# A change to a kernel

A Trainium2 kernel in raw Bass for eight cores. Each change is traced through the code before it is run; then its result is given, and at the end why.

## The reference

~~~python
import jax, jax.numpy as jnp
from jax import lax
import numpy as np
D_MODEL = 2048
BATCH = 16
SEQ = 2048
DEPTH = 1
DEC_BATCH = 32
DEC_SEQ = 32
PAST_LEN = 2048
CHUNK = 64
N_META = 16
MIX_WIDTH = D_MODEL
POOL_WIDTH = MIX_WIDTH // 2
CONV_WIDTH = MIX_WIDTH - POOL_WIDTH
POOL_WINDOWS = (2, 4, 8, 16)
POOL_GROUPS = len(POOL_WINDOWS)
POOL_GC = POOL_WIDTH // POOL_GROUPS
POOL_HIST = max(POOL_WINDOWS) - 1
CONV_HEADS = 8
CONV_K = 3
CONV_HIST = CONV_K - 1
IN_WIDTH = POOL_WIDTH + 3 * CONV_WIDTH
D_FF = 4 * D_MODEL
EPS = 1e-6
kernel_name = "hymba_pool_shortconv_stream_step"
def _rmsnorm(x, g):
    xf = x.astype(jnp.float32)
    r = lax.rsqrt(jnp.mean(xf * xf, axis=-1, keepdims=True) + EPS)
    return (xf * r * g.astype(jnp.float32)).astype(x.dtype)
def _pool_mixer(u, hist, hist_valid, w_pool, scale):
    B, L, C = u.shape
    ext = jnp.concatenate([hist.astype(u.dtype), u], axis=1)
    extf = ext.astype(jnp.float32)
    cs = jnp.concatenate([jnp.zeros((B, 1, C), jnp.float32), jnp.cumsum(extf, axis=1)], axis=1)
    valid = jnp.concatenate([jnp.full((POOL_HIST,), hist_valid, jnp.float32), jnp.ones((L,), jnp.float32)])
    cv = jnp.concatenate([jnp.zeros((1,), jnp.float32), jnp.cumsum(valid)])
    H1 = POOL_HIST + 1
    parts = []
    for g, w in enumerate(POOL_WINDOWS):
        sl = slice(g * POOL_GC, (g + 1) * POOL_GC)
        s = cs[:, H1:H1 + L, sl] - cs[:, H1 - w:H1 - w + L, sl]
        n = cv[H1:H1 + L] - cv[H1 - w:H1 - w + L]
        parts.append(s / n[None, :, None])
    mean = jnp.concatenate(parts, axis=-1)
    d = (mean - u.astype(jnp.float32)).astype(u.dtype).reshape(B, L, POOL_GROUPS, POOL_GC)
    y = jnp.einsum('blgc,gcd->blgd', d, w_pool).reshape(B, L, C) * scale
    return y, ext[:, -POOL_HIST:]
def _short_conv_mixer(bg, cg, v, hist, conv_w):
    z = cg * v
    L = z.shape[1]
    ext = jnp.concatenate([hist.astype(z.dtype), z], axis=1)
    out = ext[:, 0:L] * conv_w[0]
    for k in range(1, CONV_K):
        out = out + ext[:, k:k + L] * conv_w[k]
    return bg * out, ext[:, -CONV_HIST:]
def _layer(x, pool_hist, conv_hist, hist_valid, norm1_g, w_in, w_pool, pool_scale,
           conv_w, w_out, norm2_g, w_up, w_down):
    hn = _rmsnorm(x, norm1_g)
    proj = jnp.einsum('bld,de->ble', hn, w_in)
    u = proj[..., :POOL_WIDTH]
    bg = proj[..., POOL_WIDTH:POOL_WIDTH + CONV_WIDTH]
    cg = proj[..., POOL_WIDTH + CONV_WIDTH:POOL_WIDTH + 2 * CONV_WIDTH]
    v = proj[..., POOL_WIDTH + 2 * CONV_WIDTH:]
    y_pool, new_pool = _pool_mixer(u, pool_hist, hist_valid, w_pool, pool_scale)
    y_conv, new_conv = _short_conv_mixer(bg, cg, v, conv_hist, conv_w)
    mix = jnp.concatenate([y_pool, y_conv], axis=-1)
    x = x + jnp.einsum('ble,ed->bld', mix, w_out)
    hn2 = _rmsnorm(x, norm2_g)
    a = jax.nn.relu(jnp.einsum('bld,df->blf', hn2, w_up))
    x = x + jnp.einsum('blf,fd->bld', a * a, w_down)
    return x, new_pool, new_conv
def setup_inputs(seed: int = 0) -> dict:
    key = jax.random.key(seed)
    ks = jax.random.split(key, 16)
    f32 = jnp.float32
    x_prompt = jax.random.normal(ks[0], (BATCH, SEQ, D_MODEL), f32)
    x_sample = jax.random.normal(ks[1], (DEC_BATCH, DEC_SEQ, D_MODEL), f32)
    cache_pool = jax.random.normal(ks[2], (DEPTH, DEC_BATCH, POOL_HIST, POOL_WIDTH), f32)
    cache_conv = jax.random.normal(ks[3], (DEPTH, DEC_BATCH, CONV_HIST, CONV_WIDTH), f32)
    meta_tokens = jax.random.normal(ks[4], (N_META, D_MODEL), f32)
    norm1_g = 1.0 + 0.05 * jax.random.normal(ks[5], (DEPTH, D_MODEL), f32)
    w_in = jax.random.normal(ks[6], (DEPTH, D_MODEL, IN_WIDTH), f32) * D_MODEL ** -0.5
    w_pool = jax.random.normal(ks[7], (DEPTH, POOL_GROUPS, POOL_GC, POOL_GC), f32) * POOL_GC ** -0.5
    pool_scale = 1.0 + 0.1 * jax.random.normal(ks[8], (DEPTH, POOL_WIDTH), f32)
    conv_w = jax.random.normal(ks[9], (DEPTH, CONV_K, CONV_WIDTH), f32) * CONV_K ** -0.5
    w_out = jax.random.normal(ks[10], (DEPTH, MIX_WIDTH, D_MODEL), f32) * MIX_WIDTH ** -0.5
    norm2_g = 1.0 + 0.05 * jax.random.normal(ks[11], (DEPTH, D_MODEL), f32)
    w_up = jax.random.normal(ks[12], (DEPTH, D_MODEL, D_FF), f32) * D_MODEL ** -0.5
    w_down = jax.random.normal(ks[13], (DEPTH, D_FF, D_MODEL), f32) * D_FF ** -0.5
    final_g = 1.0 + 0.05 * jax.random.normal(ks[14], (D_MODEL,), f32)
    return {"x_prompt": x_prompt, "x_sample": x_sample, "cache_pool": cache_pool,
            "cache_conv": cache_conv, "meta_tokens": meta_tokens, "norm1_g": norm1_g,
            "w_in": w_in, "w_pool": w_pool, "pool_scale": pool_scale, "conv_w": conv_w,
            "w_out": w_out, "norm2_g": norm2_g, "w_up": w_up, "w_down": w_down,
            "final_g": final_g}
def reference(x_prompt, x_sample, cache_pool, cache_conv, meta_tokens, norm1_g, w_in, w_pool,
              pool_scale, conv_w, w_out, norm2_g, w_up, w_down, final_g):
    bp = x_prompt.shape[0]
    meta = jnp.broadcast_to(meta_tokens.astype(x_prompt.dtype)[None], (bp, N_META, x_prompt.shape[-1]))
    hp = jnp.concatenate([meta, x_prompt], axis=1)
    hs = x_sample
    zp_pool = jnp.zeros((bp, POOL_HIST, POOL_WIDTH), x_prompt.dtype)
    zp_conv = jnp.zeros((bp, CONV_HIST, CONV_WIDTH), x_prompt.dtype)
    sp_pool, sp_conv, ss_pool, ss_conv = [], [], [], []
    for l in range(DEPTH):
        hp, p_pool, p_conv = _layer(hp, zp_pool, zp_conv, 0.0, norm1_g[l], w_in[l], w_pool[l],
                                    pool_scale[l], conv_w[l], w_out[l], norm2_g[l], w_up[l], w_down[l])
        hs, s_pool, s_conv = _layer(hs, cache_pool[l], cache_conv[l], 1.0, norm1_g[l], w_in[l], w_pool[l],
                                    pool_scale[l], conv_w[l], w_out[l], norm2_g[l], w_up[l], w_down[l])
        sp_pool.append(p_pool)
        sp_conv.append(p_conv)
        ss_pool.append(s_pool)
        ss_conv.append(s_conv)
    y_prompt = _rmsnorm(hp, final_g)[:, N_META:]
    y_sample = _rmsnorm(hs, final_g)
    state_pool_prompt = jnp.stack(sp_pool, axis=0)
    state_conv_prompt = jnp.stack(sp_conv, axis=0)
    state_pool_sample = jnp.stack(ss_pool, axis=0)
    state_conv_sample = jnp.stack(ss_conv, axis=0)
    return (y_prompt, y_sample, state_pool_prompt, state_conv_prompt, state_pool_sample, state_conv_sample)
~~~

## The kernel

This version passes the check below. Parts that the changes do not touch are left out, as marked.

~~~python
import numpy as np
from contextlib import ExitStack
import concourse.bass as bass
import concourse.mybir as mybir
from concourse.bass_utils import run_bass_kernel_spmd
F32 = mybir.dt.float32
BF16 = mybir.dt.bfloat16
AF = mybir.ActivationFunctionType
ALU = mybir.AluOpType
P = 128
D = 2048
KC = D // P
EIN = 4096
DFF = 8192
SEQ = 2048
T = 512
NSL = 7
PCE = 2048
NPIECE = 272
EPS = 1e-6
POOL_W = (2, 4, 8, 16)
N_CORES = 8
class Res:
    __slots__ = ("name", "last_write", "reads")
    def __init__(self, name):
        self.name = name
        self.last_write = None
        self.reads = []
class Sched:
    ENGS = ("pe", "act", "dve", "pool", "sp")
    def __init__(self, nc):
        self.nc = nc
        self.ops = {e: [] for e in self.ENGS}
        self.prog = {}
        self._ctx = []
    def new_sem(self, name):
        cm = self.nc.semaphore(name)
        s = cm.__enter__()
        self._ctx.append(cm)
        return s
    def dma_sem(self, name):
        return [self.new_sem(name), 0]
    def close(self):
        for cm in reversed(self._ctx):
            cm.__exit__(None, None, None)
    def eng_sem(self, e):
        if e not in self.prog:
            self.prog[e] = [self.new_sem("prog_" + e), 0]
        return self.prog[e]
    def op(self, eng, fn, reads=(), writes=(), dma_sem=None, extra_waits=(), signal=True):
        waits = [w for w in extra_waits if w is not None]
        for r in reads:
            if r.last_write is not None:
                waits.append(r.last_write)
        for w in writes:
            if w.last_write is not None:
                waits.append(w.last_write)
            waits.extend(w.reads)
        if dma_sem is not None:
            dma_sem[1] += 16
            tok = (dma_sem[0], dma_sem[1])
            inc = (dma_sem[0], 16)
        elif signal:
            ps = self.eng_sem(eng)
            ps[1] += 1
            tok = (ps[0], ps[1])
            inc = (ps[0], 1)
        else:
            tok = None
            inc = None
        self.ops[eng].append((fn, waits, inc))
        if tok is not None:
            for r in reads:
                r.reads.append(tok)
            for w in writes:
                w.last_write = tok
                w.reads = []
        return tok
    def switch(self, old, new):
        top = {}
        for r in old:
            toks = list(r.reads)
            if r.last_write is not None:
                toks.append(r.last_write)
            for (s, v) in toks:
                if id(s) not in top or top[id(s)][1] < v:
                    top[id(s)] = (s, v)
        for r in new:
            r.last_write = None
            r.reads = list(top.values())
    def replay(self, eng, handle):
        waited = {}
        own = self.prog.get(eng, [None])[0]
        for fn, waits, inc in self.ops[eng]:
            need = {}
            for (s, v) in waits:
# ... lines 97 to 109 left out
def build_program():
    nc = bass.Bass("TRN2", target_bir_lowering=False, dynamic_dma_scratch_size=4096)
    def din(name, shape):
        return nc.dram_tensor(name, shape, F32, kind="ExternalInput").ap()
    def dout(name, shape):
        return nc.dram_tensor(name, shape, F32, kind="ExternalOutput").ap()
# ... lines 116 to 125 left out
    w_up = din("w_up", [32, 4, P, 1024])
    w_down = din("w_down", [16, 4, P, 2048])
# ... lines 128 to 133 left out
    wsc = nc.dram_tensor("wsc", [NPIECE, P, PCE], BF16, kind="Internal").ap()
    es = ExitStack()
    def sb(name, shape, dt):
        return es.enter_context(nc.sbuf_tensor(name, shape, dt))
# ... lines 138 to 141 left out
    W = sb("wbuf", [P, NSL, PCE], BF16)
# ... lines 143 to 160 left out
    ps = es.enter_context(nc.psum_tensor("ps", [P, 8, 512], F32))
# ... lines 162 to 176 left out
    xn1 = [hdb[:, 4, :], hdb[:, 5, :], hdb[:, 6, :], tpb[:, 4 * T:8 * T]]
# ... lines 178 to 182 left out
    def xT(h, c):
        return pl[:, 2 * h + c // 8, c % 8, :]
    def mixT(c):
        return pl[:, 4 + c // 8, c % 8, :]
    def dT(c):
        return pl[:, 6, c, :]
    def czb(jj):
        return scrA[:, jj * 516:(jj + 1) * 516]
    def accb(jj):
        return scrA[:, 2064 + jj * 512:2064 + (jj + 1) * 512]
    S = Sched(nc)
    op = S.op
    def rl(name, n):
        return [Res(name + str(i)) for i in range(n)]
# ... lines 197 to 201 left out
    Rst = rl("wst", 4)
# ... lines 203 to 221 left out
    FRONT_H = Rcz + Racc + Ruext + Rspq
    MLP_H = [r for a in Rhd for r in a]
    def RxT(h, c):
        return Rp[2 * h + c // 8][c % 8]
    def Rmix(c):
        return Rp[4 + c // 8][c % 8]
    def RxnA(b):
        return Rp[4 + b // 2][(b % 2) * 4:(b % 2) * 4 + 4]
    def RxnB(b):
        return Rt[2 * b:2 * b + 2]
# ... lines 232 to 234 left out
    Rxn1 = [Rhd[4], Rhd[5], Rhd[6], Rt[2:4]]
# ... lines 236 to 239 left out
    dstg = [S.dma_sem("dstg%d" % k) for k in range(4)]
# ... lines 241 to 249 left out
    def next_bank():
        b = ring["i"] % ring["n"]
        ring["i"] += 1
        return b
    def align_ring(m):
        if ring["n"] % m == 0:
            ring["i"] = (ring["i"] + m - 1) // m * m
    def mk_sub(kind, s_, r0, nrows, first, states, nseg=1, L=None, extra=None):
        srcs = [xp[s_, r0 + b * P:r0 + (b + 1) * P, :] for b in range(nrows // P)]
        dsts = [yp[s_, r0 + b * P:r0 + (b + 1) * P, :] for b in range(nrows // P)]
        if extra is not None:
            srcs.append(extra[0])
            dsts.append(extra[1])
        nblk_ = len(srcs)
        return dict(kind=kind, T=nblk_ * P, nblk=nblk_, nseg=nseg, L=(L or nblk_ * P), first=first,
                    xblk=srcs, yblk=dsts, states=states)
    subs = []
    for q in range(4):
        sts = [(True, 0, 15, spp[0]), (False, 0, 2, scp[0])] if q == 3 else []
        subs.append(mk_sub("p", 0, q * 512, 512, q == 0, sts))
    for q in range(5):
        subs.append(mk_sub("p", 1, q * 384, 384, q == 0, []))
    subs.append(mk_sub("m", 1, 1920, 128, False,
                       [(True, 45, 15, spp[1]), (True, 60, 60, sps), (False, 6, 2, scp[1]), (False, 8, 8, scs)],
                       nseg=8, L=32, extra=(xsm, ysm)))
    supers = [(subs[2 * i], subs[2 * i + 1]) for i in range(5)]
    UPH = (3, 5, 1, 4, 2, 6, 7)
    EARLY = {(0, 0): 0, (0, 1): 1, (1, 0): 2, (1, 1): 3}
    EARLY.update({(0, 2 + i): 4 + i for i in range(5)})
    EARLY.update({(1, 2 + i): 9 + i for i in range(5)})
    LAID = {v: 7 * g_ + i_ for (g_, i_), v in EARLY.items()}
    seq = []
    for si in range(len(supers)):
        for h in range(2):
            seq += [(si, "in", h, p) for p in range(32)]
            seq += [(si, "out", h, p) for p in range(16)]
        for hp in range(8):
            seq += [(si, "up", hp, k) for k in range(14)]
            seq += [(si, "dn", hp, j * 7 + ph) for j in range(2) for ph in range(7)]
    def sc_index(d):
        si, kind, a, b = d
        if kind == "in":
            return b
        if kind == "out":
            return 32 + b
        return 48 + a * 28 + (0 if kind == "up" else 14) + b
    uses = [0] * len(seq)
    left = [0] * len(seq)
    wst_ = {"issued": 0, "used": 0, "unit": 0}
    tasks = []
    def sub_ap(q, n=1):
        gi, half = divmod(q, 2)
        return W[:, gi % NSL, half * 1024:half * 1024 + n * 1024]
    def sub_res(q, n=1):
        gi, half = divmod(q, 2)
        return Rsub[2 * (gi % NSL) + half:2 * (gi % NSL) + half + n]
    def write_back(gi):
        k = gi % NSL
        i = sc_index(seq[gi])
        op("sp", lambda e: e.dma_start(out=wsc[i], in_=W[:, k, :]),
           reads=Rsub[2 * k:2 * k + 2], writes=[Rwsc[i]], dma_sem=dwb[k])
    def swload(dst_ap, dst_res, src, sem):
        op("pool", lambda e: e.dma_start(out=dst_ap, in_=src), writes=dst_res, dma_sem=sem)
    def add_task(q, n, srcs, ap0, ap1, r0, r1, alu):
        gd = q // 2
        left[gd] += 1
        for s in srcs:
            uses[s // 2] += 1
        def emit():
            o = sub_ap(q, n)
            op("dve", lambda e: e.tensor_tensor(out=o, in0=ap0, in1=ap1, op=alu),
               reads=r0 + r1, writes=sub_res(q, n))
            left[gd] -= 1
            for s in srcs:
                uses[s // 2] -= 1
            if left[gd] == 0:
                write_back(gd)
        tasks.append((q, max([gd] + [s // 2 for s in srcs]), emit))
    def unit_up(g, q0):
        u = wst_["unit"] % 2
        wst_["unit"] += 1
        b12, b21 = st[:, 2 * u, :], st[:, 2 * u + 1, :]
        swload(b12, [Rst[2 * u]], w_up[g, 1], dstg[2 * u])
        swload(b21, [Rst[2 * u + 1]], w_up[g, 2], dstg[2 * u + 1])
        q11, q22 = q0 + 4, q0 + 1
        b11, b22 = sub_ap(q11), sub_ap(q22)
        r11, r22 = sub_res(q11), sub_res(q22)
        r12, r21 = [Rst[2 * u]], [Rst[2 * u + 1]]
        add_task(q0, 1, [q22], b12, b22, r12, r22, ALU.subtract)
        add_task(q0 + 2, 1, [q11, q22], b11, b22, r11, r22, ALU.add)
        add_task(q0 + 3, 1, [q11], b21, b11, r21, r11, ALU.subtract)
        add_task(q0 + 5, 1, [q11], b11, b12, r11, r12, ALU.add)
        add_task(q0 + 6, 1, [q22], b21, b22, r21, r22, ALU.add)
    def unit_dn(d, q0):
        u = wst_["unit"] % 2
        wst_["unit"] += 1
        b12 = st[:, 2 * u:2 * u + 2, :].rearrange("p a c -> p (a c)")
        r12 = Rst[2 * u:2 * u + 2]
        swload(b12, r12, w_down[d, 1], dstg[2 * u])
        q21, q11, t1, t2, q22, t3, t4 = [q0 + 2 * i for i in range(7)]
        add_task(t1, 2, [q11], b12, sub_ap(q11, 2), r12, sub_res(q11, 2), ALU.subtract)
        add_task(t2, 2, [q22, t1], sub_ap(q22, 2), sub_ap(t1, 2), sub_res(q22, 2), sub_res(t1, 2), ALU.subtract)
        add_task(t3, 2, [q22], sub_ap(q22, 2), b12, sub_res(q22, 2), r12, ALU.subtract)
        add_task(t4, 2, [q21, t2], sub_ap(q21, 2), sub_ap(t2, 2), sub_res(q21, 2), sub_res(t2, 2), ALU.subtract)
    def issue(gi):
        si, kind, a, b = seq[gi]
        k = gi % NSL
        if si > 0 and kind == "up" and a == 0 and b < 7:
            for half in range(2):
                at = LAID[2 * b + half]
                i = 48 + at // 2
                op("sp", lambda e, i=i, half=half, at=at: e.dma_start(
                    out=W[:, k, half * 1024:(half + 1) * 1024], in_=wsc[i][:, (at % 2) * 1024:(at % 2 + 1) * 1024]),
                   reads=[Rwsc[i]], writes=[Rsub[2 * k + half]], dma_sem=(dwl, dwh)[half][k])
        elif si > 0 or (kind in ("in", "out") and a == 1):
            i = sc_index(seq[gi])
            op("sp", lambda e: e.dma_start(out=W[:, k, :], in_=wsc[i]),
               reads=[Rwsc[i]], writes=Rsub[2 * k:2 * k + 2], dma_sem=dwl[k])
        elif kind in ("in", "out"):
            swload(W[:, k, :], Rsub[2 * k:2 * k + 2], (w_in if kind == "in" else w_out)[b], dsw[2 * k])
            write_back(gi)
        elif kind == "up":
            for half in range(2):
                g, ph = divmod(2 * b + half, 7)
                q = 2 * gi + half
                if ph == 0:
                    unit_up(4 * a + g, q)
                if ph in (1, 4):
                    swload(sub_ap(q), sub_res(q), w_up[4 * a + g, 3 if ph == 1 else 0], dsw[2 * k + half])
        else:
            j, ph = divmod(b, 7)
            if ph == 0:
                unit_dn(2 * a + j, 2 * gi)
            if ph in (0, 1, 4):
                swload(W[:, k, :], Rsub[2 * k:2 * k + 2], w_down[2 * a + j, {0: 2, 1: 0, 4: 3}[ph]], dsw[2 * k])
                write_back(gi)
    def pump():
        while wst_["issued"] < len(seq):
            gi = wst_["issued"]
            if gi >= NSL and uses[gi - NSL] > 0:
                break
            issue(gi)
            wst_["issued"] += 1
    for i_, d_ in enumerate(seq):
        uses[i_] = 2 if d_[1] == "up" else 1
    def prep(q, must):
        while tasks and tasks[0][0] <= q:
            pump()
            if tasks[0][1] >= wst_["issued"]:
                assert not must, (tasks[0], wst_)
                break
            tasks.pop(0)[2]()
        pump()
    def acquire():
        gi = wst_["used"]
        wst_["used"] += 1
        pump()
        assert gi < wst_["issued"], gi
        return gi
    def done(gi):
        uses[gi] -= 1
        pump()
    op("pool", lambda e: e.memset(idf[:], 0.0), writes=[Ridf])
    op("pool", lambda e: e.affine_select(out=idf[:], in_=idf[:], compare_op=ALU.not_equal, fill=1.0, base=0,
# ... lines 414 to 421 left out
    dxi = [S.dma_sem("dxi%d" % b) for b in range(8)]
    def load_x(eng, h, sub):
        for b in range(sub["nblk"]):
            op(eng, lambda e, b=b: e.dma_start(out=x_tm[:, 4 * h + b, :], in_=sub["xblk"][b]),
               writes=Rx[4 * h + b], dma_sem=(dxi if eng == "act" else dxt)[4 * h + b])
    load_x("act", 0, subs[0])
# ... lines 428 to 443 left out
    def seg3(ap2d, nseg, w, lo, hi):
        return ap2d.rearrange("p (s w) -> p s w", s=nseg)[:, :, lo:hi]
    INV = float(D) ** -0.5
    def make_rstd(c, np_=P):
        op("act", lambda e: e.activation(out=rstd[0:np_, c:c + 1], in_=ss[0:np_, c:c + 1], func=AF.Sqrt,
                                         bias=eps[0:np_, :]), reads=[Rss[c], Reps], writes=[Rrs[c]])
        op("dve", lambda e: e.reciprocal(out=rstd[0:np_, c:c + 1], in_=rstd[0:np_, c:c + 1]),
           reads=[Rrs[c]], writes=[Rrs[c]])
    def norm_a(src, Rsrc, dst_ap, Rdst, c):
        op("act", lambda e: e.activation(out=dst_ap, in_=src, func=AF.Square, scale=INV, accum_out=ss[:, c:c + 1]),
           reads=Rsrc, writes=Rdst + [Rss[c]])
    def norm_b(src, Rsrc, dst_ap, Rdst, c, eng):
        make_rstd(c)
        scale_block(src, Rsrc, dst_ap, Rdst, c, eng)
    def norm_block(src, Rsrc, dst_ap, Rdst, c, eng):
        norm_a(src, Rsrc, dst_ap, Rdst, c)
        norm_b(src, Rsrc, dst_ap, Rdst, c, eng)
    def scale_block(src, Rsrc, dst_ap, Rdst, c, eng):
        if eng == "dve":
            op("dve", lambda e: e.tensor_scalar(out=dst_ap, in0=src, scalar1=rstd[:, c:c + 1], scalar2=None,
                                                op0=ALU.mult), reads=Rsrc + [Rrs[c]], writes=Rdst)
        else:
            op("act", lambda e: e.mul(out=dst_ap, in_=src, mul=rstd[:, c:c + 1]), reads=Rsrc + [Rrs[c]], writes=Rdst)
    MC = 24
# ... lines 468 to 473 left out
    def meta_tr(e):
        ins = None
        for c in range(KC):
            ins = e.transpose(out=b7b[:, c * 16:(c + 1) * 16], in_=xnB[0][0:16, c * P:(c + 1) * P],
                              identity=idb[0:16, 0:16])
        return ins
# ... lines 480 to 484 left out
    def hist_tr(e):
        ins = None
        for c in range(8):
            ins = e.transpose(out=banks[7][:, c * 60:(c + 1) * 60], in_=stg_i[0:60, c * P:(c + 1) * P],
                              identity=idf[0:60, 0:60])
        return ins
# ... lines 491 to 493 left out
    def hist_tr2(e):
        ins = None
        for c in range(8):
            ins = e.transpose(out=banks[7][:, c * 8:(c + 1) * 8], in_=stg2_i[0:8, c * P:(c + 1) * P],
                              identity=idf[0:8, 0:8])
        return ins
    op("pe", hist_tr2, reads=Rstg2_i + [Ridf], writes=[Rbank[7]])
    op("dve", lambda e: e.tensor_copy(out=zh_in[:].rearrange("p c w -> p (c w)"), in_=banks[7][:, 0:64]),
       reads=[Rbank[7]], writes=[Rzh_in])
    def transposes(h, sub, src, Rsrc, gofs, chunks=range(KC), how="both", bks=None):
        nblk, Tt = sub["nblk"], sub["T"]
        for i, c in enumerate(chunks):
            bk = next_bank() if bks is None else bks[i % len(bks)]
            bb = banks[bk].bitcast(BF16)
            def tr(e, c=c, bb=bb):
                ins = None
                for b in range(nblk):
                    ins = e.transpose(out=bb[:, b * P:(b + 1) * P], in_=src[b][:, c * P:(c + 1) * P], identity=idb[:])
                return ins
# ... lines 513 to 523 left out
    def emit_win(sub, h, is_t0, hooks):
        Tt, nseg, L = sub["T"], sub["nseg"], sub["L"]
        EW = nseg * (15 + L)
        ZW = nseg * (2 + L)
# ... lines 528 to 540 left out
                def mm_meta(e):
                    ins = None
                    for kc in range(KC):
                        ins = e.matmul(banks[7][:, gi * 16:(gi + 1) * 16], lhsT=W[:, k, kc * P:(kc + 1) * P],
                                       rhs=xTm[:, kc, :], start=(kc == 0), stop=(kc == KC - 1))
                    return ins
# ... lines 547 to 555 left out
                def mm(e):
                    ins = None
                    for kc in range(KC):
                        ins = e.matmul(banks[bk][:, 0:Tt], lhsT=W[:, k, kc * P:(kc + 1) * P],
                                       rhs=xT(h, kc)[:, 0:Tt], start=(kc == 0), stop=(kc == KC - 1))
                    return ins
# ... lines 562 to 612 left out
                def mm(e, o=o, bk=bk):
                    ins = None
                    for kc in range(2):
                        ins = e.matmul(banks[bk][:, 0:Tt], lhsT=wpool[:, g, kc, o * P:(o + 1) * P],
                                       rhs=dT(2 * g + kc)[:, 0:Tt], start=(kc == 0), stop=(kc == 1))
                    return ins
# ... lines 619 to 629 left out
        for jh in range(2):
# ... lines 631 to 643 left out
            for e_ in range(4):
# ... lines 645 to 680 left out
                op("dve", lambda e, zext=zext, ac=ac, j=j: e.scalar_tensor_tensor(
                    out=ac[:, 0:ZW - 2], in0=zext[:, 1:ZW - 1], scalar=cT[:, CW + 8 + j:CW + 8 + j + 1],
                    in1=ac[:, 0:ZW - 2], op0=ALU.mult, op1=ALU.add), reads=[Rcz[e_], RcT, Racc[e_]],
                   writes=[Racc[e_]])
                op("dve", lambda e, zext=zext, ac=ac, j=j: e.scalar_tensor_tensor(
                    out=ac[:, 0:ZW - 2], in0=zext[:, 0:ZW - 2], scalar=cT[:, CW + j:CW + j + 1],
                    in1=ac[:, 0:ZW - 2], op0=ALU.mult, op1=ALU.add), reads=[Rcz[e_], RcT, Racc[e_]],
                   writes=[Racc[e_]])
                gi += 1
            for e_ in range(4):
# ... lines 691 to 702 left out
                if jh == 0:
                    pool_mm(e_)
        assert not hooks, hooks
        for (is_u, c0, ncol, sdst) in sub["states"]:
            hsrc, Rh = (uh, Ruh) if is_u else (zh, Rzh)
            sbuf_stage, Rst_ = (stg, Rstg) if is_u else (stg2, Rstg2)
            for half in range(2):
                bk = next_bank()
                def tr(e, half=half, bk=bk, hsrc=hsrc, c0=c0, ncol=ncol):
                    ins = None
                    for cc in range(4):
                        c = half * 4 + cc
                        ins = e.transpose(out=banks[bk][0:ncol, cc * P:(cc + 1) * P], in_=hsrc[:, c, c0:c0 + ncol],
                                          identity=idf[:])
                    return ins
                op("pe", tr, reads=[Rh[half * 4 + cc] for cc in range(4)] + [Ridf], writes=[Rbank[bk]])
                op("act", lambda e, half=half, bk=bk, sbuf_stage=sbuf_stage, ncol=ncol: e.activation(
                    out=sbuf_stage[0:ncol, half * 512:(half + 1) * 512], in_=banks[bk][0:ncol, :], func=AF.Copy),
                   reads=[Rbank[bk]], writes=Rst_)
            store_tokens.append(op("act", lambda e, sbuf_stage=sbuf_stage, ncol=ncol, sdst=sdst: e.dma_start(
                out=sdst, in_=sbuf_stage[0:ncol, :]), reads=Rst_, dma_sem=dstate[0 if is_u else 1]))
    def emit_wout(sub, h, xn, Rxn):
        nblk = sub["nblk"]
        align_ring(4)
        def evac(b, n, bk):
            r = 4 * h + b
            c = 8 + r
            xs_ = x_tm[:, r, n * 512:(n + 1) * 512]
            op("dve", lambda e: e.tensor_tensor(out=xs_, in0=xs_, in1=banks[bk][:, :], op=ALU.add),
               reads=[Rbank[bk], Rx[r][n]], writes=[Rx[r][n]])
            op("act", lambda e: e.activation(out=xn[b][:, n * 512:(n + 1) * 512], in_=xs_, func=AF.Square, scale=INV,
                                             accum_out=ssp[:, b * 4 + n:b * 4 + n + 1]),
               reads=[Rx[r][n]], writes=Rxn(b) + [Rssp[b]])
            if n == 1:
                op("dve", lambda e: e.scalar_tensor_tensor(out=ss[:, c:c + 1], in0=ssp[:, b * 4:b * 4 + 1], scalar=EPS,
                                                           in1=ssp[:, b * 4 + 1:b * 4 + 2], op0=ALU.add, op1=ALU.add),
                   reads=[Rssp[b]], writes=[Rss[c]])
            if n == 2:
                op("dve", lambda e: e.tensor_tensor(out=ss[:, c:c + 1], in0=ss[:, c:c + 1],
                                                    in1=ssp[:, b * 4 + 2:b * 4 + 3], op=ALU.add),
                   reads=[Rssp[b], Rss[c]], writes=[Rss[c]])
        for n in range(3):
            bks = [next_bank() for _ in range(nblk)]
            for kq in range(4):
                pc = acquire()
                k = pc % NSL
                def mm(e, k=k, bks=bks, kq=kq):
                    ins = None
                    for kk in range(4):
                        for b in range(nblk):
                            ins = e.matmul(banks[bks[b]][:, :], lhsT=mixT(kq * 4 + kk)[:, b * P:(b + 1) * P],
                                           rhs=W[:, k, kk * 512:(kk + 1) * 512], start=(kq == 0 and kk == 0),
                                           stop=(kq == 3 and kk == 3))
                    return ins
                op("pe", mm, reads=Rsub[2 * k:2 * k + 2] + [Rmix(kq * 4 + kk) for kk in range(4)],
                   writes=[Rbank[bk] for bk in bks])
                done(pc)
            for b in range(nblk):
                evac(b, n, bks[b])
        pcs = [acquire() for _ in range(4)]
        last = []
        def fin(b):
            r = 4 * h + b
            c = 8 + r
            op("act", lambda e: e.activation(out=rstd[:, c:c + 1], in_=ssp[:, b * 4 + 3:b * 4 + 4], func=AF.Sqrt,
                                             bias=ss[:, c:c + 1]), reads=[Rssp[b], Rss[c]], writes=[Rrs[c]])
            op("dve", lambda e: e.reciprocal(out=rstd[:, c:c + 1], in_=rstd[:, c:c + 1]),
               reads=[Rrs[c]], writes=[Rrs[c]])
            scale_block(x_tm[:, r, :], Rx[r], xn[b], Rxn(b), c, "act" if b == nblk - 2 else "dve")
        for b in range(nblk):
            bk = next_bank()
            last.append(bk)
            def mm(e, b=b, bk=bk):
                ins = None
                for kc in range(KC):
                    ins = e.matmul(banks[bk][:, :], lhsT=mixT(kc)[:, b * P:(b + 1) * P],
                                   rhs=W[:, pcs[kc // 4] % NSL, (kc % 4) * 512:(kc % 4 + 1) * 512],
                                   start=(kc == 0), stop=(kc == KC - 1))
                return ins
            op("pe", mm, reads=[r for pc in pcs for r in Rsub[2 * (pc % NSL):2 * (pc % NSL) + 2]] +
               [Rmix(kc) for kc in range(KC)], writes=[Rbank[bk]])
            evac(b, 3, bk)
            fin(b)
        for pc in pcs:
            done(pc)
        return last
    SUM_A, SUM_B, SUM_C = 4, 5, 6
    def plane_add(dstp, ap, bp, kc, n, Tc, alu, eng="dve"):
        o = pl[:, dstp, kc:kc + n, 0:Tc]
        i0 = pl[:, ap, kc:kc + n, 0:Tc]
        i1 = pl[:, bp, kc:kc + n, 0:Tc]
        op(eng, lambda e: e.tensor_tensor(out=o, in0=i0, in1=i1, op=alu),
           reads=Rp[ap][kc:kc + n] + Rp[bp][kc:kc + n], writes=Rp[dstp][kc:kc + n])
    UPL = {1: 4, 2: 5, 3: 0, 4: 3, 5: 6, 6: 2, 7: 1}
    hA11, hA12, hA21, hA22, hS1, hS2, hS4 = range(7)
    order = {"o": list(range(8))}
    def hsum(dstp, ap, bp, gk, Tc, alu):
        o, i0, i1 = hd[:, dstp, gk, 0:Tc], hd[:, ap, gk, 0:Tc], hd[:, bp, gk, 0:Tc]
        op("dve", lambda e: e.tensor_tensor(out=o, in0=i0, in1=i1, op=alu),
           reads=[Rhd[ap][gk], Rhd[bp][gk]], writes=[Rhd[dstp][gk]])
    def emit_mlp(si, s0, s1, nxt, second):
        T1, T2, n1, n2 = s0["T"], s1["T"], s0["nblk"], s1["nblk"]
        deferred = []
        def up_group(hp, gk, qs):
# ... lines 807 to 809 left out
            par = 4 * (gk % 2)
            t3, t1, t4, tv = par, par + 1, par + 2, par + 3
            def prod(i, bk, Tc, start):
                q = qs[i]
                prep(q, True)
                while q // 2 >= wst_["used"]:
                    acquire()
                m = UPH[i]
                plane = UPL[m]
                w = sub_ap(q)
                def mm(e):
                    ins = None
                    for kc in range(8):
                        ins = e.matmul(banks[bk][:, 0:Tc], lhsT=w[:, kc * P:(kc + 1) * P], rhs=pl[:, plane, kc, 0:Tc],
                                       start=(start and kc == 0), stop=(kc == 7), skip_group_check=True)
                    return ins
                op("pe", mm, reads=sub_res(q) + Rp[plane], writes=[Rbank[bk]])
                done(q // 2)
            def snap(t, bk):
                op("act", lambda e: e.activation(out=tp[:, t, 0:T1], in_=banks[bk][:, 0:T1], func=AF.Copy),
                   reads=[Rbank[bk]], writes=[Rt[t]])
            def dadd(t, a, bk, Tc, alu):
                op("dve", lambda e: e.tensor_tensor(out=tp[:, t, 0:Tc], in0=tp[:, a, 0:Tc], in1=banks[bk][:, 0:Tc],
                                                    op=alu), reads=[Rt[a], Rbank[bk]], writes=[Rt[t]])
            def sq_act(t, hpl, Tc):
                op("act", lambda e: e.activation(out=tp[:, t, 0:Tc], in_=tp[:, t, 0:Tc], func=AF.Relu),
                   reads=[Rt[t]], writes=[Rt[t]])
                op("act", lambda e: e.activation(out=hd[:, hpl, gk, 0:Tc], in_=tp[:, t, 0:Tc], func=AF.Square),
                   reads=[Rt[t]], writes=[Rhd[hpl][gk]])
            def sq_dve(t, hpl, Tc):
                op("dve", lambda e: e.scalar_tensor_tensor(out=hd[:, hpl, gk, 0:Tc], in0=tp[:, t, 0:Tc], scalar=0.0,
                                                           in1=tp[:, t, 0:Tc], op0=ALU.max, op1=ALU.mult),
                   reads=[Rt[t]], writes=[Rhd[hpl][gk]])
            def early():
                prod(0, bC, T1, True)
                snap(t3, bC)
                prod(1, bD, T1, True)
                dadd(t3, t3, bD, T1, ALU.add)
                sq_act(t3, hA12, T1)
            def rest():
                while deferred:
                    deferred.pop(0)()
                prod(2, bA, T1, True)
                snap(t1, bA)
                dadd(tv, t1, bD, T1, ALU.subtract)
                prep(qs[0] + 7, False)
                prod(3, bB, T1, True)
                snap(t4, bB)
                prod(4, bE, T2, True)
                dadd(t4, t4, bE, T2, ALU.add)
                dadd(t1, t1, bE, T2, ALU.subtract)
                sq_act(t4, hA21, T2)
                prep(qs[0] + 10, False)
                prod(5, bC, T2, False)
                dadd(t1, t1, bC, T2, ALU.add)
                sq_act(t1, hA22, T2)
                prep(qs[0] + 12, False)
                prod(6, bB, T1, False)
                dadd(tv, tv, bB, T1, ALU.add)
                sq_dve(tv, hA11, T1)
                prep(qs[0] + 13, False)
                def sums():
                    hsum(hS1, hA21, hA22, gk, T2, ALU.add)
                    hsum(hS2, hS1, hA11, gk, T1, ALU.subtract)
                    hsum(hS4, hA12, hS2, gk, T1, ALU.subtract)
                    hsum(hA21, hA11, hA21, gk, T2, ALU.subtract)
                deferred.append(sums)
            return early, rest
        def down_unit(hp, j, q0, ba, bb, hooks):
            nA, nB = j, j + 2
            def prod(i, plane, bks, ncell, start):
                q = q0 + 2 * i
                prep(q, True)
                pc = acquire()
                assert pc == q // 2
                w = sub_ap(q, 2)
                for b in range(ncell):
                    def mm(e, b=b):
                        ins = None
                        for kc in range(4):
                            ins = e.matmul(banks[bks[b]][:, :], lhsT=hd[:, plane, kc, b * P:(b + 1) * P],
                                           rhs=w[:, kc * 512:(kc + 1) * 512], start=(start and kc == 0),
                                           stop=(kc == 3), skip_group_check=True)
                        return ins
                    op("pe", mm, reads=sub_res(q, 2) + Rhd[plane], writes=[Rbank[bks[b]]])
                done(pc)
            def xadd(r, n, bk, m):
                o = x_tm[:, r:r + m, n * 512:(n + 1) * 512]
                op("dve", lambda e: e.tensor_tensor(out=o, in0=o, in1=ps[:, bk:bk + m, :], op=ALU.add),
                   reads=[Rx[r + i][n] for i in range(m)] + [Rbank[bk + i] for i in range(m)],
                   writes=[Rx[r + i][n] for i in range(m)])
            PH = [(hA12, bb, n1, True, 0, nA), (hA11, ba, n1, True, 0, nA), (hS1, bb, n1, True, 4, nB),
                  (hS2, ba, n1, False, 0, nB), (hS4, bb, n1, False, 0, nB), (hA21, ba, n2, False, 4, nB),
                  (hA22, ba, n2, False, 4, nA)]
            for i, (plane, bks, nc_, start, ro, n) in enumerate(PH):
                for fn in hooks.pop((j, i), []):
                    fn()
                prod(i, plane, bks, nc_, start)
                b, nb_ = 0, (nc_ if ro == 0 else n2)
                while b < nb_:
                    m = 2 if b + 1 < nb_ and (i != 5 or nb_ == 4) else 1
                    xadd(ro + b, n, bks[b], m)
                    b += m
                prep(q0 + 2 * i + 8, False)
        for hp in range(8):
            q0 = 2 * wst_["used"]
            if hp == 0:
                o = order["o"]
                if si > 0:
                    qs = [[q0 + EARLY[(g_, i_)] for i_ in range(7)] for g_ in range(2)]
                else:
                    qs = [[q0 + 7 * g_ + i_ for i_ in range(7)] for g_ in range(2)]
                two = [up_group(hp, g_, qs[g_]) for g_ in range(2)]
                two[0][0]()
                if si > 0:
                    two[1][0]()
                second([o[2], o[3], o[4], o[7]])
                if T2 < T1:
                    op("dve", lambda e: e.memset(hd[:, hS1, :, T2:T1], 0.0), writes=Rhd[hS1])
                two[0][1]()
                if si == 0:
                    two[1][0]()
                two[1][1]()
# ... lines 933 to 935 left out
            for gk in rng:
                e_, r_ = up_group(hp, gk, [q0 + 7 * gk + i_ for i_ in range(7)])
                e_()
                r_()
            while deferred:
                deferred.pop(0)()
            o = order["o"]
            bb = [o[4], o[5], o[0], o[1]]
            ba = [o[6], o[7], o[2], o[3]]
            order["o"] = bb + ba
            hooks = nxt(hp, bb, ba) if nxt is not None else {}
            for j in range(2):
                down_unit(hp, j, 2 * wst_["used"], ba, bb, hooks)
            assert not hooks, hooks
    hslots = [1, 3, 1, 3]
    def load_slot(k, src):
        op("pool", lambda e: e.dma_start(out=xsl[k], in_=src), writes=Rxsl[k], dma_sem=dxs[k])
    def sa_first(si, s0, s1, bb, ba):
        hooks = {}
        n0 = s0["nblk"]
        ks = [0, 1, 2, 0] if si == 0 else [0, 1, 2, 3]
        def at(slot, fn):
            hooks.setdefault((slot // 7, slot % 7), []).append(fn)
        def first_loads():
            for i in range(n0):
                if i == ks.index(ks[i]):
                    load_slot(ks[i], s0["xblk"][i])
        def a(i):
            norm_a(xsl[ks[i]], Rxsl[ks[i]], xnA[i], RxnA(i), i)
        def b(i):
            norm_b(xsl[ks[i]], Rxsl[ks[i]], xnA[i], RxnA(i), i, "act")
            if i == 0 and si == 0 and n0 == 4:
                load_slot(0, s0["xblk"][3])
        at(0, first_loads)
        for i, s_ in enumerate([3, 4, 5, 7][:n0]):
            at(s_, lambda i=i: a(i))
            at(s_ + 1, lambda i=i: b(i))
# ... lines 973 to 977 left out
        return hooks
    def front_hooks(s0, s1, prev):
        hooks = {}
        n1 = s1["nblk"]
        def at(gi, fn):
            hooks.setdefault(gi, []).append(fn)
        def src(i):
            return (x_tm[:, 4 + i, :], Rx[4 + i]) if prev is None else (xsl[hslots[i]], Rxsl[hslots[i]])
        dst = (xnB, RxnB) if prev is None else (xnA, RxnA)
        def a(i):
            norm_a(*src(i), dst[0][i], dst[1](i), 4 + i)
        def b(i):
            norm_b(*src(i), dst[0][i], dst[1](i), 4 + i, "act")
            if prev is not None and i + 2 < n1:
                load_slot(hslots[i + 2], s1["xblk"][i + 2])
        for i in range(n1):
            at(i, lambda i=i: a(i))
            at(i + 1, lambda i=i: b(i))
        for i in range(8):
            at(6 + i, lambda i=i: transposes(1, s1, *dst, G1, range(2 * i, 2 * i + 2)))
        if prev is not None:
            rows = [(0, b_) for b_ in range(prev[0]["nblk"])] + [(1, b_) for b_ in range(prev[1]["nblk"])]
            new = [(0, b_) for b_ in range(s0["nblk"])] + [(1, b_) for b_ in range(s1["nblk"])]
            when = {(0, 0): 5, (0, 1): 7, (0, 2): 9, (0, 3): 11, (1, 0): 17, (1, 1): 19, (1, 2): 21, (1, 3): 23}
            def load(hb):
                h, b_ = hb
                op("pool", lambda e: e.dma_start(out=x_tm[:, 4 * h + b_, :], in_=(s0, s1)[h]["xblk"][b_]),
                   writes=Rx[4 * h + b_], dma_sem=dxt[4 * h + b_])
            at(0, load_fg)
# ... lines 1007 to 1013 left out
    def load_fg():
        op("pool", lambda e: e.dma_start(out=fgb, in_=fgin.partition_broadcast(P)), writes=Rfg, dma_sem=dfg)
    def tail_a(hb):
        r = 4 * hb[0] + hb[1]
        c = 16 + r
        op("act", lambda e: e.activation(out=tjunk, in_=x_tm[:, r, :], func=AF.Square, scale=INV,
                                         accum_out=ss[:, c:c + 1]), reads=Rx[r], writes=Rtj + [Rss[c]])
    def tail_b(hb, sub):
        r = 4 * hb[0] + hb[1]
        c = 16 + r
        make_rstd(c)
        op("dve", lambda e: e.scalar_tensor_tensor(out=x_tm[:, r, :], in0=x_tm[:, r, :], scalar=rstd[:, c:c + 1],
                                                   in1=fgb, op0=ALU.mult, op1=ALU.mult),
           reads=Rx[r] + [Rrs[c]] + Rfg, writes=Rx[r])
        store_tokens.append(op("pool", lambda e: e.dma_start(out=sub["yblk"][hb[1]], in_=x_tm[:, r, :]),
                               reads=Rx[r], dma_sem=dst[r]))
    for b_ in range(4):
        norm_block(x_tm[:, b_, :], Rx[b_], xnA[b_], RxnA(b_), b_, "dve")
    transposes(0, subs[0], xnA, RxnA, G1)
    prev = None
    for si, (s0, s1) in enumerate(supers):
        if si > 0:
            S.switch(MLP_H, FRONT_H)
        T1, T2 = s0["T"], s1["T"]
        emit_win(s0, 0, si == 0, front_hooks(s0, s1, prev))
        ring["n"] = 8
        emit_wout(s0, 0, xnB, RxnB)
        hooks = {}
        for i in range(8):
            hooks[9 + i] = [lambda i=i: transposes(0, s0, xnB, RxnB, G2, range(2 * i, 2 * i + 2))]
        emit_win(s1, 1, False, hooks)
        S.switch(FRONT_H, MLP_H)
        for kc in range(0, 8, 2):
            plane_add(6, 0, 1, kc, 2, T1, ALU.add)
        last = emit_wout(s1, 1, xn1, lambda b: Rxn1[b])
        pairs = sorted(range(4), key=lambda q: sum((last.index(2 * q + z) + 1) if 2 * q + z in last else 0
                                                   for z in range(2)))
        pairs = [pairs[0], pairs[3], pairs[1], pairs[2]]
        order["o"] = [2 * q + z for q in pairs for z in range(2)]
        def second(bks):
            if T2 < T1:
                op("dve", lambda e: e.memset(pl[:, 3, :, T2:T1], 0.0), writes=Rp[3])
            transposes(1, s1, xn1, lambda b: Rxn1[b], G2, range(8, 16), "both", bks)
            for kc in range(0, 8, 2):
                plane_add(4, 0, 3, kc, 2, T1, ALU.add)
                plane_add(1, 1, 3, kc, 2, T1, ALU.subtract, "pool")
            transposes(1, s1, xn1, lambda b: Rxn1[b], G2, range(0, 8), "act", bks)
            for kc in range(0, 8, 2):
                plane_add(5, 2, 3, kc, 2, T2, ALU.add)
            for kc in range(0, 8, 2):
                plane_add(2, 2, 0, kc, 2, T2, ALU.subtract)
        nxt = None
        if si + 1 < len(supers):
            nxt = lambda hp, bb, ba, n_=supers[si + 1], si=si: sa_first(si, *n_, bb, ba) if hp == 7 else {}
        emit_mlp(si, s0, s1, nxt, second)
        prev = (s0, s1)
    load_fg()
    for h_ in range(2):
        for b_ in range(prev[h_]["nblk"]):
            tail_a((h_, b_))
            tail_b((h_, b_), prev[h_])
    assert wst_["used"] == len(seq) and not tasks, wst_
    op("sp", lambda e: (e.engine_nop() if hasattr(e, "engine_nop") else e.nop()), extra_waits=store_tokens, signal=False)
    with nc.Block() as block:
        @block.sync
        def _(e):
            S.replay("sp", e)
        @block.gpsimd
        def _(e):
            S.replay("pool", e)
        @block.scalar
        def _(e):
            S.replay("act", e)
        @block.vector
        def _(e):
            S.replay("dve", e)
        @block.tensor
        def _(e):
            S.replay("pe", e)
# ... lines 1093 to 1095 left out
def kernel(x_prompt, x_sample, cache_pool, cache_conv, meta_tokens, norm1_g, w_in, w_pool, pool_scale,
           conv_w, w_out, norm2_g, w_up, w_down, final_g):
    f = lambda a: np.ascontiguousarray(np.asarray(a, dtype=np.float32))
    x_prompt, x_sample, cache_pool, cache_conv = f(x_prompt), f(x_sample), f(cache_pool), f(cache_conv)
# ... lines 1100 to 1103 left out
    wo = f(w_out)[0].reshape(4, 4, P, 4, 512).transpose(3, 0, 2, 1, 4).reshape(16, P, 2048)
    wu = f(w_up)[0].reshape(2, 8, P, 2, 32, P).transpose(4, 0, 3, 2, 1, 5).reshape(32, 4, P, 1024)
    wd = f(w_down)[0].reshape(2, 8, 4, P, 2, 2, 512).transpose(1, 5, 0, 4, 3, 2, 6).reshape(16, 4, P, 2048)
    shared = {
# ... lines 1108 to 1120 left out
    R = res.results
# ... lines 1122 to 1130 left out
~~~

## The check

Each version is built for the chip and then run in the instruction-level simulator with its race detector on. The run must end, and the outputs must be finite and agree with the reference within bounds. A version can fail by a data race, a semaphore race, a deadlock, NaN or inf, wrong values, a read of memory that it has not written, or a refusal by the build. The simulator fills memory that was never written with NaN and refuses most reads of bytes that still belong to an earlier tile.

## Change 1, to the kernel above

~~~diff
--- before.py
+++ after.py
@@ -721,7 +721,7 @@
                    reads=[Rbank[bk]], writes=Rst_)
             store_tokens.append(op("act", lambda e, sbuf_stage=sbuf_stage, ncol=ncol, sdst=sdst: e.dma_start(
                 out=sdst, in_=sbuf_stage[0:ncol, :]), reads=Rst_, dma_sem=dstate[0 if is_u else 1]))
-    def emit_wout(sub, h, xn, Rxn):
+    def emit_wout(sub, h, xn, Rxn, ahead=0):
         nblk = sub["nblk"]
         align_ring(4)
         def evac(b, n, bk):
@@ -781,6 +781,8 @@
                 return ins
             op("pe", mm, reads=[r for pc in pcs for r in Rsub[2 * (pc % NSL):2 * (pc % NSL) + 2]] +
                [Rmix(kc) for kc in range(KC)], writes=[Rbank[bk]])
+            if b == nblk - 1 and ahead:
+                prep(2 * wst_["used"] + ahead, False)
             evac(b, 3, bk)
             fin(b)
         for pc in pcs:
@@ -843,31 +845,34 @@
             def early():
                 prod(0, bC, T1, True)
                 snap(t3, bC)
+                prep(qs[0] + 3, False)
                 prod(1, bD, T1, True)
                 dadd(t3, t3, bD, T1, ALU.add)
                 sq_act(t3, hA12, T1)
             def rest():
                 while deferred:
                     deferred.pop(0)()
+                prep(qs[0] + 4, False)
                 prod(2, bA, T1, True)
                 snap(t1, bA)
                 dadd(tv, t1, bD, T1, ALU.subtract)
-                prep(qs[0] + 7, False)
+                prep(qs[0] + 5, False)
                 prod(3, bB, T1, True)
                 snap(t4, bB)
+                prep(qs[0] + 6, False)
                 prod(4, bE, T2, True)
                 dadd(t4, t4, bE, T2, ALU.add)
                 dadd(t1, t1, bE, T2, ALU.subtract)
                 sq_act(t4, hA21, T2)
-                prep(qs[0] + 10, False)
+                prep(qs[0] + 7, False)
                 prod(5, bC, T2, False)
                 dadd(t1, t1, bC, T2, ALU.add)
                 sq_act(t1, hA22, T2)
-                prep(qs[0] + 12, False)
+                prep(qs[0] + 8, False)
                 prod(6, bB, T1, False)
                 dadd(tv, tv, bB, T1, ALU.add)
                 sq_dve(tv, hA11, T1)
-                prep(qs[0] + 13, False)
+                prep(qs[0] + 9, False)
                 def sums():
                     hsum(hS1, hA21, hA22, gk, T2, ALU.add)
                     hsum(hS2, hS1, hA11, gk, T1, ALU.subtract)
@@ -910,7 +915,7 @@
                     m = 2 if b + 1 < nb_ and (i != 5 or nb_ == 4) else 1
                     xadd(ro + b, n, bks[b], m)
                     b += m
-                prep(q0 + 2 * i + 8, False)
+                prep(q0 + 2 * i + 4, False)
         for hp in range(8):
             q0 = 2 * wst_["used"]
             if hp == 0:
@@ -1045,7 +1050,7 @@
         S.switch(FRONT_H, MLP_H)
         for kc in range(0, 8, 2):
             plane_add(6, 0, 1, kc, 2, T1, ALU.add)
-        last = emit_wout(s1, 1, xn1, lambda b: Rxn1[b])
+        last = emit_wout(s1, 1, xn1, lambda b: Rxn1[b], 5 if si == 0 else 0)
         pairs = sorted(range(4), key=lambda q: sum((last.index(2 * q + z) + 1) if 2 * q + z in last else 0
                                                    for z in range(2)))
         pairs = [pairs[0], pairs[3], pairs[1], pairs[2]]
~~~

### Trace

1. The hunks in order.
 - `emit_wout` gains `ahead=0`.
 - After the last block's matmul in `emit_wout`, `prep(2 * wst_["used"] + ahead, False)` may put weight tasks on the vector queue before `evac(b, 3, bk)`.
 - `early()` gains `prep(qs[0] + 3, False)` after product 0.
 - `rest()` now has 4 (new), 5 (was 7), 6 (new), 7 (was 10), 8 (was 12), 9 (was 13) as its lookaheads. Touched: `W` halves, `st`, `tasks`, `uses`, `issued`.
 - `down_unit` looks ahead `q0 + 2 * i + 4` instead of `+ 8`.
 - The call for `s1` passes 5 when `si == 0`.

2. The `ahead` hunk: can it read slots not loaded, or stall for ever? At that point four `out` pieces are acquired and not done. Take the first `up` piece as gi 0; the held pieces are -4 to -1. `pump` breaks at gi 3, since `uses[-4]` is 1, so pieces 0 to 2 are issued and unit 0 is registered. Tasks up to q 5 are q 0, 2, 3, 5, with sources q 1 and q 4 (gi 0 and 2). Each has `tasks[0][1]` at most 2, below 3, so they are emitted. Their slots were last read by the n = 2 matmuls, done before, and `swload` takes `writes=dst_res`, so it waits for those reads. Every wait in `op` is a token of an op recorded earlier, and each engine queue follows the recorded order, so no cycle can arise here. This place closes. For later supers no tasks exist, because `issue` takes the `wsc` branches, and `ahead` is 0.

3. What does a smaller lookahead put at risk? Dependencies come from the order of recording: an `op` sees `last_write` of its resources when it is recorded. A task recorded late reads whatever was last recorded into its source. Sources in `W` are guarded: `add_task` raises `uses[s // 2]` and `pump` breaks on `uses[gi - NSL] > 0`. The other source is the staging buffer `st`, named by `Rst`, and no `uses` count covers it. `unit_up` chooses it by `u = wst_["unit"] % 2`, so unit n + 2 reloads the buffers of unit n as soon as its first piece is issued. The question is whether the tasks of unit n are always recorded by then.

4. Unit 0 against unit 2. Per `hp`, units begin at q 0, 7, 14, 21. Unit 2 begins in gi 7, which needs `uses[0] == 0`. Piece 0 holds q 1, which is q22 of unit 0, and the last task (q 6) lists q22 as a source. So unit 0's tasks are all recorded before gi 7 is issued. This pair closes through the q22 count.

5. Unit 1 against unit 3. Unit 1 begins at q 7, the second half of gi 3; its q22 is q 8 (gi 4) and its q11 is q 11 (gi 5). Unit 3 begins at q 21, the second half of gi 10 (2*10+1 = 21, `divmod(21, 7)` = (3, 0)). `issue(10)` needs `uses[3] == 0`. Piece 3 holds q 6 and q 7, both sums, and is a source of no task, so its count is 2: the products of q 6 and q 7. Nothing ties it to q 9, 10, 12, 13. The parity of `u` is 1 for both units (four up units and two down units per `hp` keep parity the same each round).

6. The old order at this place. At the end of `rest()` of group 0, `prep(qs[0] + 13, False)` reaches q 13. Products 0 to 6 are done, so `uses[0]`, `uses[1]`, `uses[2]` are 0 and pieces to gi 9 are issued. Tasks q 7, 9, 10, 12, 13 need gi 6 at most, so all are recorded before the product of q 7 frees gi 3.

7. The new order. The end of group 0's `rest()` has `prep(qs[0] + 9, False)`, recording q 7 and q 9 only; q 10 fails `tasks[0][0] <= q`. Next comes `early()` of group 1: `prod(0, bC, T1, True)` runs `prep(7, True)`, the matmul, then `done(3)`. `uses[3]` goes 1 to 0, and `pump` calls `issue(10)`. It runs `unit_up(4 * a + 3, 21)`, which records `swload(b12, [Rst[2 * u]], w_up[g, 1], ...)` and the same for `b21`, with u = 1: `st[:, 2, :]` and `st[:, 3, :]`.

8. Only after that does the new `prep(qs[0] + 3, False)`, with `qs[0]` = 7, reach q 10. Its task is `add_task(q0 + 3, 1, [q11], b21, b11, ...)`, reading `Rst[3]`, whose `last_write` is now unit 3's load. q 12 (`b11 + b12`) and q 13 (`b21 + b22`) read `st` later still. The vector engine waits for unit 3's load and combines group 3's off-diagonal blocks with group 1's diagonal ones.

9. Is there an escape? Could `issued` have stalled below 10 at `done(3)`? `uses[0]` to `uses[2]` are 0 by products 0 to 6 and by tasks 0 to 6, so gi 7 to 9 are issued by then. In `hp == 0` of super 0 the order is `two[0][0]`, `two[0][1]`, `two[1][0]`, the same as for later groups. The omitted lines of `up_group` stand before the bank choice and lines 933-935 stand before the group loop; `qs`, `prep`, `prod` and `done` used above are all printed. No escape is found.

10. Would a detector stop it before a comparison? The load waits for earlier recorded reads of `Rst`, and the tasks wait for its completion token, so accesses are ordered and no race follows. The bytes are written and finite. An assertion in `prep` needs a source beyond `issued`; unit sources lie at most two or three pieces ahead, inside the seven-slot window.

11. `down_unit` with `+ 4`: unit d fills seven whole pieces, and t4 is recorded by `prep(q, True)` at its last product at the latest. The same buffer is loaded again 14 pieces later for the next up unit, past the window of seven. t2 needs piece 4 and t4 needs piece 6, both issued within the window. This closes.

12. Effect. In each `hp` of super 0, three of the seven operands of group 1 are wrong, so a quarter of the hidden units carry random wrong weights. `write_back` stores them in `wsc`, and the later supers reload them. The outputs `y_prompt` and `y_sample` are finite and far off. The forecast is wrong values, on every schedule, because recording order is fixed at build; nothing else competes with it.

Verdict before the run: it gives wrong values (chance of passing: 4 in 100).

### Result

The version gave wrong values.

~~~text
output 0 (16, 2048, 2048): relative error 3.735e-01 (under 2e-2 is asked for); farthest at (10, 1971, 1260): 0.13478945195674896 for -2.7986884117126465
output 1 (32, 32, 2048): relative error 4.824e-01 (under 2e-2 is asked for); farthest at (16, 13, 1967): -1.595011830329895 for 1.0928301811218262
output 2 (1, 16, 15, 1024): relative error 2.870e-03 (under 2e-2 is asked for); farthest at (0, 8, 5, 341): -0.5909882187843323 for -0.5783772468566895
output 3 (1, 16, 2, 1024): relative error 4.083e-03 (under 2e-2 is asked for); farthest at (0, 4, 1, 140): -8.51524829864502 for -8.472368240356445
output 4 (1, 32, 15, 1024): relative error 2.870e-03 (under 2e-2 is asked for); farthest at (0, 20, 7, 629): 0.32019343972206116 for 0.33435702323913574
output 5 (1, 32, 2, 1024): relative error 4.069e-03 (under 2e-2 is asked for); farthest at (0, 12, 0, 406): -5.273876667022705 for -5.242376327514648
~~~

## Trying a fix

Steps 5 to 8 found it: outputs 0 and 1, at 3.735e-01 and 4.824e-01, carry group 1's wrong operands; `prep(qs[0] + 9, False)` set it off. A repair must hold piece 10 until q 13 is recorded; counting that in `uses[3]` keeps the short lookaheads.

~~~diff
--- before.py
+++ after.py
@@ -340,5 +340,5 @@
         add_task(q0 + 3, 1, [q11], b21, b11, r21, r11, ALU.subtract)
         add_task(q0 + 5, 1, [q11], b11, b12, r11, r12, ALU.add)
-        add_task(q0 + 6, 1, [q22], b21, b22, r21, r22, ALU.add)
+        add_task(q0 + 6, 1, [q22, q0], b21, b22, r21, r22, ALU.add)
     def unit_dn(d, q0):
         u = wst_["unit"] % 2
~~~

Tasks leave the list in order, so the last task of an up unit now keeps the unit's first piece counted until every reader of `st` is recorded. `issue(10)` then follows q 13. The new risk is a failed assertion from a stalled `pump`, but q 13 needs gi 6 at most and pieces to gi 9 are issued. Down units already hold piece 3 through t4, recorded after t3. A pass is likely. Chance of passing: 93 in 100.

The patched version passed the check.

The pass confirms that holding piece 10 until q 13 is recorded removes the wrong values; the patched version was not run on a chip. It cures the fault and keeps every shortened lookahead, and gives up the early issue of piece 10 at `done(3)`. For units 0 and 2, `q0` repeats the piece of `q22` and adds nothing; for unit 3 it also holds piece 17, whose issue loads nothing. The word "must" above is too strict: staging buffers not shared by units 1 and 3 would need no hold on piece 10 (not run). No other printed place needs the same mend.

## Why change 1 failed

`op` takes dependencies in recording order, so a staging buffer may be reloaded only after every task that reads the earlier load is recorded. The rule comes from the code: a reader recorded late finds the newer `last_write`. In the passing kernel `prep(qs[0] + 13, False)` of the group before supplied that order, with no count behind it. A chip would get the same program and the same wrong weights (not run).

The trace in hindsight. The forecast was right by the true cause; steps 5 to 8 decided it.

Step 11 is false: "loaded again 14 pieces later" holds for `j` = 0 only. For `j` = 1 the unit starts at gi 21 and the reload comes in gi 31, 10 later and only 5 after t3's piece 26. It closes because gi 24 (t2) is a source of t4, recorded after t3.

Step 12 is false: "a quarter of the hidden units" holds for `s1` only. `hA12` uses products 0 and 1, both right, so `s0` has an eighth.

Outputs 2 to 5 within bounds fit a fault after the mixer. Step 7 is loose: q 7 is recorded earlier, by `prep(qs[0] + 7, False)`, and the call with 9 adds q 9 alone; what is missing is the same. Step 9 is unsupported where it puts the omitted lines of `up_group` before the bank choice: no printed line sets `bA` to `bE`, so those lines most likely hold it. The fault does not turn on the banks. No printed line sets `rng` either, so the order of the groups for later `hp` is inferred; for `hp == 0` the calls of groups 0 and 1 are printed.

To carry over. When a lookahead that also fixes recording order is shortened, check each buffer its tasks read for a count, or another fixed order of recording, that keeps the reload after the last reader; here the `W` slots had one and the `st` staging buffers had none of their own.
